# Recurrent and attention layer with a top-4-of-32 expert mixture

A Trainium2 kernel in raw Bass, and a series of changes to it. Each change is traced through the code, then its result is given.

The kernel runs six stages; `stage_e`, the expert mixture, loops over `n_items` items of up to 256 rows, each belonging to one expert. In every item the sync engine streams twelve weight chunks through six `w_st` slots, the scalar and vector engines split each chunk into `w_hi` and `w_lo`, and the tensor engine multiplies them with the gathered rows or with the activations made from them. The gpsimd engine gathers rows from `m.h2_d`, multiplies the gated activations, and scatters the finished `y_rows` to `m.expert_d`. Each engine has its own `Fori` loop, and semaphore counts that grow by a fixed amount per item order writers and readers. `stage_f` then sums four expert rows and the residual for each token.

## The inputs

The reference program's inputs, by name, type and shape:

~~~text
x: float32 [1, 1024, 1024]
ln1_w: float32 [1, 1024]
w_in: float32 [1, 1024, 2568]
conv_w: float32 [1, 4, 512]
conv_b: float32 [1, 512]
w_rg_a: float32 [1, 8, 64, 64]
b_rg_a: float32 [1, 512]
w_rg_i: float32 [1, 8, 64, 64]
b_rg_i: float32 [1, 512]
rg_lambda: float32 [1, 512]
b_forget: float32 [1, 8]
q_norm_w: float32 [1, 64]
k_norm_w: float32 [1, 64]
rec_out_norm_w: float32 [1, 512]
attn_out_norm_w: float32 [1, 512]
w_out: float32 [1, 1024, 1024]
ln2_w: float32 [1, 1024]
w_router: float32 [1, 1024, 32]
b_router: float32 [1, 32]
w_gate_up: float32 [1, 32, 1024, 2048]
b_gate_up: float32 [1, 32, 2048]
w_down: float32 [1, 32, 1024, 1024]
b_down: float32 [1, 32, 1024]
~~~

## The kernel

This version passes the check below. Parts that the changes do not touch are left out, as marked.

~~~python
from contextlib import ExitStack
import concourse.bass as bass
from concourse import mybir
P = 128
D = 1024
S = 1024
T = S // P
KT = D // P
DR = 512
CT = DR // P
H, HD = 8, 64
TAPS = 4
E_, TOPK = 32, 4
CHUNK = 256
NB = CHUNK // P
ITEMS = E_ + TOPK * S // CHUNK
EPS = 1e-6
LIMIT, ALPHA = 7.0, 1.702
F32, F32R, BF16, I32, U32 = (mybir.dt.float32, mybir.dt.float32r, mybir.dt.bfloat16, mybir.dt.int32,
                             mybir.dt.uint32)
ACT = mybir.ActivationFunctionType
ALU = mybir.AluOpType
AX = mybir.AxisListType
KIB = 1024
def f32(ap):
    return ap.bitcast(F32)
class Chain:
    def __init__(self, eng, sem):
        self.eng, self.sem, self.n = eng, sem, 0
# ... lines 30 to 33 left out
def stage_a(nc, m, a):
    with ExitStack() as ctx:
        def at(name, shape, dt, off):
            return nc.alloc_sbuf_tensor_at("A_" + name, shape, dt, offset=m.base + off)
        def sem(name):
            return ctx.enter_context(nc.semaphore("A_" + name))
        def psum(name, shape):
            return ctx.enter_context(nc.psum_tensor("A_" + name, shape, F32))
# ... lines 42 to 106 left out
        NW = 20
# ... lines 108 to 113 left out
        def _(sp):
            for t in range(T):
                sp.dma_start(x_rows[:, t, :], a.x[0, t * P:(t + 1) * P, :]).then_inc(x_in[t], 16)
                if t % 2 == 1 and t < 6:
                    n = t // 2
                    sp.dma_start(w_st[n][:], a.w_in[0, :, col(n):col(n) + P].rearrange("(k p) n -> p k n", p=P)
                                 ).then_inc(w_in_s[n], 16)
            for n in range(3, NW):
                sp.wait_ge(wlo_s, n - 2)
                sp.dma_start(w_st[n % 3][:], a.w_in[0, :, col(n):col(n) + P].rearrange("(k p) n -> p k n", p=P)
                             ).then_inc(w_in_s[n % 3], 16)
        @block.gpsimd
        def _(pool):
            for row, src in ((0, a.ln1_w[0]), (8, a.conv_w[0].rearrange("t c -> (t c)")), (24, a.conv_b[0]),
                             (28, a.b_rg_a[0]), (32, a.b_rg_i[0]), (36, a.rg_lambda[0]),
                             (42, a.rec_out_norm_w[0]), (46, a.attn_out_norm_w[0])):
                n = src.shape[0] // P
                pool.dma_start(prm_rows[row:row + n, :], src.rearrange("(k p) -> k p", p=P)).then_inc(prm_in, 16)
            for row, src in ((40, a.q_norm_w), (41, a.k_norm_w)):
                for half in range(2):
                    pool.dma_start(prm_rows[row:row + 1, half * HD:(half + 1) * HD], src).then_inc(prm_in, 16)
            pool.dma_start(bf[:], a.b_forget[0:1, :].to_broadcast([P, H])).then_inc(prm_in, 16)
            pool.dma_start(wf_st[:], a.w_in[0, :, 5 * DR:5 * DR + H].rearrange("(k p) n -> p k n", p=P)
                           ).then_inc(prm_in, 16)
            step = Chain(pool, pool_step)
            step(pool.memset(m.ident[:], 0.0))
            step(pool.affine_select(out=m.ident[:], in_=m.ident[:], compare_op=ALU.not_equal, fill=1.0, base=0,
                                    pattern=[[-1, P]], channel_multiplier=1))
            step(pool.tensor_copy(m.ident_b[:], m.ident[:]))
            step(pool.memset(m.head_ones[:], 0.0))
            step(pool.memset(m.head_ones[0:HD, 0:HD], 1.0 / HD))
            step(pool.memset(m.head_ones[HD:P, HD:P], 1.0 / HD))
            step(pool.memset(m.rec_ones[:], 1.0 / DR))
            step(pool.memset(m.mask_b[:], 0.0))
            step(pool.affine_select(out=m.mask_b[:], in_=m.mask_b[:], compare_op=ALU.is_ge, fill=-1e30, base=0,
                                    pattern=[[-1, P]], channel_multiplier=1))
            step(pool.memset(u_pad[:, 0:TAPS], 0.0))
            step(pool.memset(wa[:], 0.0))
            step(pool.memset(wi[:], 0.0))
            pool.memset(sm[:, 480:481], 0.0).then_inc(consts, 1)
            for c in range(CT):
                for half in range(2):
                    lo, hi = half * HD, (half + 1) * HD
                    pool.dma_start(wa[lo:hi, c, lo:hi], a.w_rg_a[0, 2 * c + half]).then_inc(wblk_in, 16)
                    pool.dma_start(wi[lo:hi, c, lo:hi], a.w_rg_i[0, 2 * c + half]).then_inc(wblk_in, 16)
        N_PRM = 14 * 16
# ... lines 160 to 162 left out
            def split_hi(n):
                act.wait_ge(w_in_s[n % 3], 16 * (n // 3 + 1))
                if n < 16:
                    if n >= 2:
                        act.wait_ge(proj_s, n - 1)
                    act.activation(w_hi[n % 2][:], w_st[n % 3][:], ACT.Copy).then_inc(whi_s, 1)
                else:
                    if n == 16:
                        act.wait_ge(rec_s, CT)
                    act.activation(v_hi[:, :, (n - 16) * P:(n - 15) * P], w_st[n % 3][:], ACT.Copy).then_inc(whi_s, 1)
# ... lines 173 to 240 left out
        def _(dve):
# ... lines 242 to 247 left out
            def log1p_exp(w, turn):
                e, one, diff, mask, log = (q[:, 0:w] for q in (zexp, zone, zdiff, zmask, zlog))
                dve.wait_ge(lam_exp, turn)
                dve.tensor_scalar(one, e, 1.0, None, ALU.add).then_inc(lam_one, 1)
                dve.wait_ge(lam_one, turn)
                step(dve.tensor_scalar(diff, one, -1.0, None, ALU.add))
# ... lines 254 to 285 left out
            step(dve.tensor_scalar(decay_pos, z[:, 0:CT], 8.0, None, ALU.mult))
            dve.tensor_scalar(decay_neg, z[:, 0:CT], -8.0, None, ALU.mult).then_inc(lam_s, 1)
            dve.wait_ge(fhi_s, 1)
            dve.tensor_tensor(wf_lo[:], wf_st[:], f32(wf_hi[:]), ALU.subtract).then_inc(flo_s, 1)
# ... lines 290 to 425 left out
def stage_b(nc, m, a):
    with ExitStack() as ctx:
        def at(name, shape, dt, off):
            return nc.alloc_sbuf_tensor_at("B_" + name, shape, dt, offset=m.base + off)
        def sem(name):
            return ctx.enter_context(nc.semaphore("B_" + name))
# ... lines 432 to 439 left out
        p_s = [ctx.enter_context(nc.psum_tensor(f"B_p_s{i}", [P, S], F32)) for i in range(2)]
        p_t = ctx.enter_context(nc.psum_tensor("B_p_t", [P, S], F32))
        p_o = [ctx.enter_context(nc.psum_tensor(f"B_p_o{i}", [P, DR], F32)) for i in range(2)]
# ... lines 443 to 448 left out
        NS = len(steps)
        WO_AT = {8 * k + 4: k for k in range(KT)}
        block = ctx.enter_context(nc.Block())
        @block.sync
        def _(sp):
            for k in range(KT):
                if k:
                    sp.wait_ge(wo_lo_s, k)
                sp.dma_start(wo_st[:], a.w_out[0, k * P:(k + 1) * P, :]).then_inc(wo_in, 16)
        @block.tensor
        def _(pe):
# ... lines 460 to 469 left out
            def score(n):
# ... lines 471 to 474 left out
                L = P * (i + 1)
# ... lines 476 to 513 left out
        def _(act):
            for n in range(NS):
                i, h = steps[n]
                L = P * (i + 1)
                act.wait_ge(neg_s, n + 1)
                act.activation(scores[n % 3][:, 0:L], scores[n % 3][:, 0:L], ACT.Exp, bias=neg_top[:, n:n + 1],
                               accum_out=m.row_sum[:, n:n + 1]).then_inc(exp_s, 1)
                if n % 2 == 0:
                    act.wait_ge(turn_mm, n + 1)
                    if n >= 2:
                        act.wait_ge(pv_mm, n - 1)
                    act.activation(probs_t[n % 2][:, 0:L], p_t[:, 0:L], ACT.Copy).then_inc(turn_act, 1)
                if n in WO_AT:
                    k = WO_AT[n]
                    act.wait_ge(wo_in, 16 * (k + 1))
                    act.activation(m.wo_hi[:, k, :], wo_st[:], ACT.Copy).then_inc(wo_hi_s, 1)
        @block.vector
        def _(dve):
# ... lines 532 to 543 left out
            def subtract(n):
                i, h = steps[n]
                L = P * (i + 1)
# ... lines 547 to 552 left out
                dve.wait_ge(score_s, n + 1)
                dve.tensor_scalar(neg_top[:, n:n + 1], top[:, n:n + 1], -1.0, None, ALU.mult).then_inc(neg_s, 1)
            def out_rows(i):
                dve.wait_ge(exp_s, H * (i + 1))
# ... lines 557 to 579 left out
def stage_c(nc, m, a):
    with ExitStack() as ctx:
        def at(name, shape, dt, off):
            return nc.alloc_sbuf_tensor_at("C_" + name, shape, dt, offset=m.base + off)
        def sem(name):
            return ctx.enter_context(nc.semaphore("C_" + name))
# ... lines 586 to 600 left out
        p_m = [ctx.enter_context(nc.psum_tensor(f"C_p_m{i}", [P, 512], F32)) for i in range(2)]
        p_o = [ctx.enter_context(nc.psum_tensor(f"C_p_o{i}", [P, D], F32)) for i in range(2)]
        p_l = ctx.enter_context(nc.psum_tensor("C_p_l", [P, E_], F32))
# ... lines 604 to 613 left out
        def _(sp):
            sp.dma_start(ln2_row[:], a.ln2_w[0:1, :].to_broadcast([P, D])).then_inc(in_s, 16)
            sp.dma_start(w_router[:], a.w_router[0].rearrange("(k p) n -> p k n", p=P)).then_inc(in_s, 16)
            sp.dma_start(br_row[:], a.b_router[0:1, :].to_broadcast([P, E_])).then_inc(in_s, 16)
            for t in range(T + 2):
                if t < T:
                    if t >= 2:
                        sp.wait_ge(x2_s, t - 1)
                    sp.dma_start(x_res[t % 2][:], a.x[0, t * P:(t + 1) * P, :]).then_inc(x_in[t % 2], 16)
                if t >= 2:
                    q = t - 2
                    sp.wait_ge(x2_s, q + 1)
                    sp.dma_start(m.x2_d[q * P:(q + 1) * P, :], x2[q % 2][:]).then_inc(x2_out[q % 2], 16)
                    sp.wait_ge(h2_s, q + 1)
                    sp.dma_start(m.h2_d[q * P:(q + 1) * P, :], h2[q % 2][:]).then_inc(h2_out[q % 2], 16)
            for i in range(2):
                sp.wait_ge(x2_out[i], 16 * (T // 2))
                sp.wait_ge(h2_out[i], 16 * (T // 2))
# ... lines 632 to 670 left out
        def _(dve):
# ... lines 672 to 676 left out
            for t in range(T):
                dve.tensor_scalar(m.att[:, t, :], m.att[:, t, :], att_rs[:, t:t + 1], None, ALU.mult).then_inc(att_n, 1)
            dve.wait_ge(ms_mm, CT)
            for half in range(2):
                r = slice(half * 512, (half + 1) * 512)
                step(dve.tensor_scalar(rec_rs[:, r], p_o[0][:, r], EPS, None, ALU.add))
                dve.reciprocal(rec_rs[:, r], rec_rs[:, r]).then_inc(rs_pre, 1)
            dve.wait_ge(rs_ok, 1)
# ... lines 685 to 716 left out
        def _(pe):
# ... lines 718 to 732 left out
            def project(t):
# ... lines 734 to 739 left out
                for half in range(2):
                    w = slice(half * 512, (half + 1) * 512)
                    for k in range(2 * CT):
                        o_ = p_o[t % 2][:, w]
                        pe.matmul(o_, mix_hi[:, k, r], m.wo_hi[:, k, w], start=k == 0, stop=False)
                        pe.matmul(o_, mix_hi[:, k, r], m.wo_lo[:, k, w], start=False, stop=False)
                        ins = pe.matmul(o_, mix_lo[:, k, r], m.wo_hi[:, k, w], start=False, stop=k == 2 * CT - 1)
                ins.then_inc(out_mm, 1)
            def turn(t):
# ... lines 749 to 775 left out
def stage_d(nc, m, a):
    NI = ITEMS + 1
    SLOTB = NB * NI
    FAR = 8193
    TK = T * TOPK
    with ExitStack() as ctx:
# ... lines 782 to 790 left out
        def sem(name):
            return ctx.enter_context(nc.semaphore("D_" + name))
        top8, idx8 = at("top8", [P, T, 8], F32), at("idx8", [P, T, 8], U32)
        idx_f, ex, esum = at("idx_f", [P, TK], F32), at("ex", [P, T, TOPK], F32), at("esum", [P, T], F32)
        iota_e, iota_lo, iota_hi = at("iota_e", [P, E_], F32), at("iota_lo", [P, P], F32), at("iota_hi", [P, SLOTB], F32)
        row_no = at("row_no", [P, TK], F32)
# ... lines 797 to 807 left out
        p_pos = ctx.enter_context(nc.psum_tensor("D_p_pos", [P, T, E_], F32))
        p_cnt = ctx.enter_context(nc.psum_tensor("D_p_cnt", [P, E_], F32))
        p_tab = ctx.enter_context(nc.psum_tensor("D_p_tab", [P, 2, SLOTB], F32))
        p_b = ctx.enter_context(nc.psum_tensor("D_p_b", [P, 32, E_], F32))
        dve_step, pool_step = sem("dve_step"), sem("pool_step")
        consts, gap_s, ex_s, chosen_s, pos_mm, lo_s, tab_mm = (sem(n) for n in (
            "consts", "gap_s", "ex_s", "chosen_s", "pos_mm", "lo_s", "tab_mm"))
        bias_in, bias_mm, bias_s = sem("bias_in"), sem("bias_mm"), sem("bias_s")
        block = ctx.enter_context(nc.Block())
        @block.sync
        def _(sp):
            sp.dma_start(bgu_rows[:], a.b_gate_up[0]).then_inc(bias_in, 16)
            sp.dma_start(bd_rows[:], a.b_down[0]).then_inc(bias_in, 16)
        @block.gpsimd
        def _(pool):
            step = Chain(pool, pool_step)
            for ap, pattern, base, mult in ((iota_e, [[1, E_]], 0, 0), (iota_lo, [[1, P]], 0, 0),
                                            (iota_hi, [[1, SLOTB]], 0, 0), (row_no, [[P, T], [S, TOPK]], 1, 1),
                                            (iota_i, [[1, NI]], 0, 0)):
                step(pool.iota(ap[:], pattern=pattern, base=base, channel_multiplier=mult,
                               allow_small_or_imprecise_dtypes=True))
            step(pool.memset(ones_b[:], 1.0))
            step(pool.affine_select(out=tri[:], in_=ones_b[:], compare_op=ALU.is_gt, fill=0.0, base=0,
                                    pattern=[[1, P]], channel_multiplier=-1))
            pool.memset(z[:], 0.0).then_inc(consts, 1)
        @block.scalar
        def _(act):
            act.wait_ge(gap_s, 1)
            act.activation(ex[:], ex[:], ACT.Exp).then_inc(ex_s, 1)
            act.wait_ge(bias_mm, 1)
            act.activation(m.bias[:], p_b[:, 0:24, :].rearrange("p j e -> p e j"), ACT.Copy).then_inc(bias_s, 1)
        @block.vector
        def _(dve):
            step = Chain(dve, dve_step)
            for t in range(T):
                step(dve.max(top8[:, t, :], m.logits[:, t, :]))
                step(dve.max_index(idx8[:, t, :], top8[:, t, :], m.logits[:, t, :]))
            dve.tensor_tensor(ex[:], top8[:, :, 0:TOPK], top8[:, :, 0:1].to_broadcast([P, T, TOPK]),
                              ALU.subtract).then_inc(gap_s, 1)
            step(dve.tensor_copy(idx_f[:].rearrange("p (t k) -> p t k", k=TOPK), idx8[:, :, 0:TOPK]))
            dve.wait_ge(consts, 1)
            step(dve.tensor_tensor(picked[:], iota_e[:].unsqueeze(1).to_broadcast([P, TK, E_]),
                                   idx_f[:].unsqueeze(2).to_broadcast([P, TK, E_]), ALU.is_equal))
            step(dve.tensor_reduce(chosen[:], picked[:].rearrange("p (t k) e -> p t e k", k=TOPK), AX.X, ALU.add))
            dve.tensor_copy(chosen_b[:], chosen[:]).then_inc(chosen_s, 1)
            dve.wait_ge(ex_s, 1)
            step(dve.tensor_reduce(esum[:], ex[:], AX.X, ALU.add))
            step(dve.reciprocal(esum[:], esum[:]))
            step(dve.tensor_tensor(ex[:], ex[:], esum[:].unsqueeze(2).to_broadcast([P, T, TOPK]), ALU.mult))
            dve.wait_ge(pos_mm, 2)
            step(dve.tensor_copy(cnt[:], p_cnt[:]))
            step(dve.tensor_scalar(nch[:], cnt[:], 0.0, None, ALU.is_gt))
            for q in range(1, S // CHUNK):
                step(dve.tensor_scalar(part[:], cnt[:], float(q * CHUNK), None, ALU.is_gt))
                step(dve.tensor_tensor(nch[:], nch[:], part[:], ALU.add))
            step(dve.memset(part[:], 1.0))
            step(dve.tensor_tensor_scan(out=end[:], data0=part[:], data1=nch[:], initial=0.0, op0=ALU.mult, op1=ALU.add))
            step(dve.tensor_tensor(first[:], end[:], nch[:], ALU.subtract))
            step(dve.tensor_scalar(first[:], first[:], float(CHUNK), None, ALU.mult))
            step(dve.tensor_tensor(place_in[:], p_pos[:], first[:].unsqueeze(1).to_broadcast([P, T, E_]), ALU.add))
            step(dve.tensor_tensor(slot_of[:].rearrange("p (t k) e -> p t k e", k=TOPK),
                                   picked[:].rearrange("p (t k) e -> p t k e", k=TOPK),
                                   place_in[:].unsqueeze(2).to_broadcast([P, T, TOPK, E_]), ALU.mult))
            step(dve.tensor_reduce(dest[:], slot_of[:], AX.X, ALU.add))
            step(dve.tensor_copy(dest_i[:], dest[:]))
            step(dve.tensor_scalar(lo_i[:], dest_i[:], P - 1, None, ALU.bitwise_and))
            step(dve.tensor_scalar(hi_i[:], dest_i[:], 7, None, ALU.logical_shift_right))
            step(dve.tensor_copy(lo_f[:], lo_i[:]))
            step(dve.tensor_copy(hi_f[:], hi_i[:]))
            ex_q = ex[:].rearrange("p t k -> p (t k)")
            for q in range(TK):
                dve.tensor_scalar(one_lo[:, q, :], iota_lo[:], lo_f[:, q:q + 1], None, ALU.is_equal)
                dve.tensor_scalar(val_hi[:, q, 0, :], iota_hi[:], hi_f[:, q:q + 1], row_no[:, q:q + 1],
                                  ALU.is_equal, ALU.mult)
                dve.tensor_scalar(val_hi[:, q, 1, :], iota_hi[:], hi_f[:, q:q + 1], ex_q[:, q:q + 1],
                                  ALU.is_equal, ALU.mult).then_inc(lo_s, 1)
            step(dve.tensor_tensor(cmp_[:], end[0:1, :].unsqueeze(1).to_broadcast([1, NI, E_]),
                                   iota_i[:].unsqueeze(2).to_broadcast([1, NI, E_]), ALU.is_le))
            step(dve.tensor_reduce(eid[:], cmp_[:], AX.X, ALU.add))
            step(dve.tensor_scalar(eid[:], eid[:], float(E_ - 1), None, ALU.min))
            step(dve.tensor_tensor(cmp_[:], iota_e[0:1, :].unsqueeze(1).to_broadcast([1, NI, E_]),
                                   eid[:].unsqueeze(2).to_broadcast([1, NI, E_]), ALU.is_equal))
# ... lines 890 to 904 left out
            step(dve.tensor_copy(ids_i[:], ids_f[:]))
            step(dve.tensor_scalar(ids_i[:], ids_i[:], S - 1, None, ALU.bitwise_and))
            step(dve.tensor_copy(ids_f[:], ids_i[:]))
            step(dve.tensor_tensor(ids_f[:], ids_f[:], far[:], ALU.add))
            step(dve.tensor_copy(m.rows_in[:], ids_f[:]))
        @block.tensor
        def _(pe):
            pe.wait_ge(bias_in, 32)
            for j in range(24):
                src = bgu_rows[:, j * P:(j + 1) * P] if j < 16 else bd_rows[:, (j - 16) * P:(j - 15) * P]
                ins = pe.transpose(p_b[:, j, :], src, m.ident[0:E_, 0:E_])
            ins.then_inc(bias_mm, 1)
            pe.wait_ge(consts, 1)
            pe.wait_ge(chosen_s, 1)
            for t in range(T):
                ins = pe.matmul(p_pos[:, t, :], tri[:], chosen_b[:, t, :], start=True, stop=t == 0)
                for s_ in range(t):
                    ins = pe.matmul(p_pos[:, t, :], ones_b[:], chosen_b[:, s_, :], start=False, stop=s_ == t - 1)
            ins.then_inc(pos_mm, 1)
            for t in range(T):
                ins = pe.matmul(p_cnt[:], ones_b[:], chosen_b[:, t, :], start=t == 0, stop=t == T - 1)
            ins.then_inc(pos_mm, 1)
            for q in range(TK):
                pe.wait_ge(lo_s, q + 1)
                ins = pe.matmul(p_tab[:].rearrange("p a b -> p (a b)"), one_lo[:, q, :],
                                val_hi[:, q, :, :].rearrange("p a b -> p (a b)"), start=q == 0, stop=q == TK - 1)
            ins.then_inc(tab_mm, 1)
WIDTHS = (128, 160, 192, 256)
def stage_e(nc, m, a):
    NC = 12
    CW = 256
    ST, RI = 6, 4
    NP = 4
    with ExitStack() as ctx:
        def at(name, shape, dt, off):
            return nc.alloc_sbuf_tensor_at("E_" + name, shape, dt, offset=m.base + off)
        def sem(name):
            return ctx.enter_context(nc.semaphore("E_" + name))
        w_st = [at(f"w_st{i}", [P, KT, CW], F32, 8 * KIB * i) for i in range(ST)]
        w_hi = [at(f"w_hi{i}", [P, KT, CW], F32R, (48 + 8 * i) * KIB) for i in range(RI)]
        w_lo = [at(f"w_lo{i}", [P, KT, CW], F32R, (80 + 8 * i) * KIB) for i in range(RI)]
        x_hi, x_lo = (at(n, [P, KT, CHUNK], F32R, (112 + 8 * i) * KIB) for i, n in enumerate(("x_hi", "x_lo")))
        a_hi, a_lo = (at(n, [P, KT, CHUNK], F32R, (128 + 8 * i) * KIB) for i, n in enumerate(("a_hi", "a_lo")))
        rows = at("rows", [P, NB, D], F32, 144 * KIB)
        y_t = at("y_t", [P, KT, CHUNK], F32, 152 * KIB)
        y_rows = at("y_rows", [P, NB, D], F32, 160 * KIB)
        gate, sig, up = ([at(f"{n}{i}", [P, 2, CHUNK], F32, (168 + 4 * q + 2 * i) * KIB) for i in range(2)]
                         for q, n in enumerate(("gate", "sig", "up")))
        bias = at("bias", [P, 24], F32, 180 * KIB)
        gates = at("gates", [P, NB], F32, 180 * KIB + 128)
        idx_in = at("idx_in", [P, NB], U32, 180 * KIB + 192)
        idx_out = at("idx_out", [P, NB], U32, 180 * KIB + 256)
        p_g, p_u, p_d, p_t = ([ctx.enter_context(nc.psum_tensor(f"E_{n}{i}", [P, 2, 256], F32)) for i in range(2)]
                              for n in ("p_g", "p_u", "p_d", "p_t"))
        w_in = [sem(f"w_in{i}") for i in range(ST)]
        hi_s, lo_s, chunk_mm = sem("hi_s"), sem("lo_s"), sem("chunk_mm")
        gate_s, up_s, yt_s, y_rows_s = sem("gate_s"), sem("up_s"), sem("yt_s"), sem("y_rows_s")
        FREE = 2
        sig_s, clip_s, prod_s, act_s = sem("sig_s"), sem("clip_s"), sem("prod_s"), sem("act_s")
        a_hi_s, a_lo_s = sem("a_hi_s"), sem("a_lo_s")
        x_mm, x_hi_s, x_lo_s, y_mm = sem("x_mm"), sem("x_hi_s"), sem("x_lo_s"), sem("y_mm")
        gathered, scattered = sem("gathered"), sem("scattered")
        bias_s, gates_s, idx_s = sem("bias_s"), sem("gates_s"), sem("idx_s")
        cleared, gone_s = sem("cleared"), sem("gone_s")
        def by_width(eng, n, body):
            def pick(ws):
                if len(ws) == 1:
                    body(ws[0])
                    return
                with eng.If(n <= ws[0]):
                    body(ws[0])
                with eng.Else():
                    pick(ws[1:])
            pick(WIDTHS)
        def item(eng, i, field, hi):
            return eng.value_load(m.items[0:1, bass.ds(i, 1), field], min_val=0, max_val=hi)
        def count(eng):
            return eng.value_load(m.n_items[0:1, 0:1], min_val=1, max_val=ITEMS - 1)
        block = ctx.enter_context(nc.Block())
        @block.sync
        def _(sp):
            def load(e, c):
                if c < 8:
                    j, up_half = c // 2, c % 2
                    src = a.w_gate_up[0][bass.ds(e, 1), :, up_half * D + j * CW:up_half * D + (j + 1) * CW]
                else:
                    src = a.w_down[0][bass.ds(e, 1), :, (c - 8) * CW:(c - 7) * CW]
                sp.dma_start(w_st[c % ST][:], src.rearrange("o (k p) n -> p (o k) n", p=P)).then_inc(w_in[c % ST], 16)
            n_items = count(sp)
            e0 = item(sp, 0, 0, E_ - 1)
            for c in range(ST):
                load(e0, c)
            with sp.Fori(0, n_items) as i:
                e = item(sp, i, 0, E_ - 1)
                e_next = item(sp, i + 1, 0, E_ - 1)
                for c in range(NC):
                    sp.wait_ge(lo_s, NC * i + c + 1)
                    load(e if c + ST < NC else e_next, (c + ST) % NC)
            for s_ in range(ST):
                sp.wait_ge(w_in[s_], 16 * (2 * n_items + 1))
            sp.sem_inc(gone_s, 1)
        @block.gpsimd
        def _(pool):
            pool.memset(rows[:], 0.0).then_inc(cleared, 1)
            pool.wait_ge(cleared, 1)
            pool.memset(y_rows[:], 0.0).then_inc(cleared, 1)
            pool.wait_ge(cleared, 2)
            for s_ in (gate_s, up_s, yt_s, y_rows_s):
                pool.memset(y_t[:], 0.0).then_inc(s_, FREE)
                pool.wait_ge(s_, FREE)
            def gather(i, k):
                pool.tensor_copy(idx_in[:], m.rows_in[:, bass.ds(i * NB, NB)]).then_inc(idx_s, 1)
                pool.wait_ge(idx_s, k)
                pool.sem_inc(gone_s, 1)
                for b in range(NB):
                    pool.indirect_dma_start(rows[:, b, :], None, m.h2_d, bass.IndirectOffsetOnAxis(ap=idx_in[:, b:b + 1], axis=0),
                                            bounds_check=token_max, oob_is_err=False).then_inc(gathered, 16)
            n_items = count(pool)
            token_max, row_max = pool.to_reg(S - 1), pool.to_reg(TOPK * S - 1)
            gather(0, 1)
            pool.wait_ge(x_mm, NP)
            pool.wait_ge(gathered, 16 * NB)
            gather(1, 2)
            with pool.Fori(0, n_items) as i:
                n = item(pool, i, 1, CHUNK)
                def products(w):
                    for j in range(NP):
                        pool.wait_ge(sig_s, NP * i + j + 1)
                        pool.tensor_tensor(sig[j % 2][:, :, 0:w], gate[j % 2][:, :, 0:w], sig[j % 2][:, :, 0:w],
                                           ALU.mult).then_inc(prod_s, 1)
                        pool.wait_ge(prod_s, NP * i + j + 1)
                        pool.wait_ge(clip_s, NP * i + j + 1)
                        pool.tensor_tensor(up[j % 2][:, :, 0:w], up[j % 2][:, :, 0:w], sig[j % 2][:, :, 0:w],
                                           ALU.mult).then_inc(act_s, 1)
                by_width(pool, n, products)
                pool.wait_ge(x_mm, NP * (i + 2))
                pool.wait_ge(gathered, 16 * NB * (i + 2))
                gather(i + 2, 2 * i + 3)
                pool.wait_ge(scattered, 16 * NB * i)
                pool.tensor_copy(idx_out[:], m.rows_out[:, bass.ds(i * NB, NB)]).then_inc(idx_s, 1)
                pool.wait_ge(idx_s, 2 * i + 4)
                pool.wait_ge(y_rows_s, FREE + NP * (i + 1))
                pool.sem_inc(gone_s, 1)
                for b in range(NB):
                    pool.indirect_dma_start(m.expert_d, bass.IndirectOffsetOnAxis(ap=idx_out[:, b:b + 1], axis=0),
                                            y_rows[:, b, :], None, bounds_check=row_max,
                                            oob_is_err=False).then_inc(scattered, 16)
            pool.wait_ge(gathered, 16 * NB * (n_items + 2))
            pool.wait_ge(scattered, 16 * NB * n_items)
            pool.sem_inc(gone_s, 1)
        @block.scalar
        def _(act):
            def split_hi(c):
                act.activation(w_hi[c % RI][:], w_st[c % ST][:], ACT.Copy).then_inc(hi_s, 1)
            def x_part(i, g):
                act.wait_ge(x_mm, NP * i + g + 1)
                act.activation(x_hi[:, 4 * (g % 2):4 * (g % 2) + 4, (g // 2) * P:(g // 2 + 1) * P],
                               p_t[g % 2][:].rearrange("p a (b n) -> p (a b) n", n=P), ACT.Copy).then_inc(x_hi_s, 1)
            n_items = count(act)
            for c in range(RI):
                act.wait_ge(w_in[c], 16)
                split_hi(c)
            for g in range(NP):
                x_part(0, g)
            with act.Fori(0, n_items) as i:
                n = item(act, i, 1, CHUNK)
                act.wait_ge(y_rows_s, FREE + NP * i)
                act.activation(gates[:], m.gates[:, bass.ds(i * NB, NB)], ACT.Copy).then_inc(gates_s, 1)
                def body(w):
                    def sigmoid(j):
                        act.wait_ge(gate_s, FREE + NP * i + j + 1)
                        act.activation(sig[j % 2][:, :, 0:w], gate[j % 2][:, :, 0:w], ACT.Sigmoid, scale=ALPHA
                                       ).then_inc(sig_s, 1)
                    def act_hi(j):
                        act.wait_ge(act_s, NP * i + j + 1)
                        act.activation(a_hi[:, 2 * j:2 * j + 2, 0:w], up[j % 2][:, :, 0:w], ACT.Copy).then_inc(a_hi_s, 1)
                    def y_part(j):
                        act.wait_ge(y_mm, NP * i + j + 1)
                        if j == 0:
                            act.wait_ge(scattered, 16 * NB * i)
                            act.wait_ge(gates_s, i + 1)
                        nb = -(-w // P)
                        for b in range(nb):
                            ins = act.activation(y_rows[:, b, j * CW:(j + 1) * CW], p_t[j % 2][:, b, :], ACT.Copy,
                                                 scale=gates[:, b:b + 1])
                        ins.then_inc(y_rows_s, 1)
                    for c in range(NC):
                        cc = c + RI
                        if c in (1, 3, 5, 7):
                            sigmoid(c // 2)
                        if c == 7:
                            act_hi(3)
                        act.wait_ge(chunk_mm, NC * i + c + 1)
                        act.wait_ge(w_in[cc % ST], 16 * (2 * i + cc // ST + 1))
                        split_hi(cc)
                        if c in (1, 3, 5):
                            act_hi(c // 2)
                        if c == 7:
                            x_part(i + 1, 0)
                            x_part(i + 1, 1)
                        if c == 8:
                            x_part(i + 1, 2)
                            x_part(i + 1, 3)
                        if c >= 10:
                            y_part(c - 10)
                    y_part(2)
                    y_part(3)
                by_width(act, n, body)
        @block.vector
        def _(dve):
            def split_lo(k, c):
                dve.wait_ge(hi_s, k)
                dve.tensor_tensor(w_lo[c % RI][:], w_st[c % ST][:], f32(w_hi[c % RI][:]), ALU.subtract).then_inc(lo_s, 1)
            def x_part(i, g):
                dve.wait_ge(x_hi_s, NP * i + g + 1)
                r = (slice(None), slice(4 * (g % 2), 4 * (g % 2) + 4), slice((g // 2) * P, (g // 2 + 1) * P))
                dve.tensor_tensor(x_lo[r], p_t[g % 2][:].rearrange("p a (b n) -> p (a b) n", n=P), f32(x_hi[r]),
                                  ALU.subtract).then_inc(x_lo_s, 1)
            n_items = count(dve)
            for c in range(RI):
                split_lo(c + 1, c)
            for g in range(NP):
                x_part(0, g)
            with dve.Fori(0, n_items) as i:
                e = item(dve, i, 0, E_ - 1)
                n = item(dve, i, 1, CHUNK)
                dve.wait_ge(yt_s, FREE + NP * i)
                dve.tensor_copy(bias[:], m.bias[:, bass.ds(e, 1), :].rearrange("p o j -> p (o j)")).then_inc(bias_s, 1)
                def body(w):
                    def clip_gate(j):
                        if j == 0:
                            dve.wait_ge(bias_s, i + 1)
                        dve.wait_ge(chunk_mm, NC * i + 2 * j + 1)
                        for h in range(2):
                            ins = dve.tensor_scalar(gate[j % 2][:, h, 0:w], p_g[j % 2][:, h, 0:w],
                                                    bias[:, 2 * j + h:2 * j + h + 1], LIMIT, ALU.add, ALU.min)
                        ins.then_inc(gate_s, 1)
                    def clip_up(j):
                        dve.wait_ge(chunk_mm, NC * i + 2 * j + 2)
                        for h in range(2):
                            ins = dve.tensor_scalar(up[j % 2][:, h, 0:w], p_u[j % 2][:, h, 0:w],
                                                    bias[:, 8 + 2 * j + h:9 + 2 * j + h], LIMIT, ALU.add, ALU.min)
                        ins.then_inc(up_s, 1)
                        dve.wait_ge(up_s, FREE + NP * i + j + 1)
                        dve.tensor_scalar(up[j % 2][:, :, 0:w], up[j % 2][:, :, 0:w], -LIMIT, 1.0, ALU.max, ALU.add
                                          ).then_inc(clip_s, 1)
                    def act_lo(j):
                        dve.wait_ge(a_hi_s, NP * i + j + 1)
                        dve.tensor_tensor(a_lo[:, 2 * j:2 * j + 2, 0:w], up[j % 2][:, :, 0:w],
                                          f32(a_hi[:, 2 * j:2 * j + 2, 0:w]), ALU.subtract).then_inc(a_lo_s, 1)
                    def y_part(j):
                        dve.wait_ge(chunk_mm, NC * i + 8 + j + 1)
                        for h in range(2):
                            ins = dve.tensor_scalar(y_t[:, 2 * j + h, 0:w], p_d[j % 2][:, h, 0:w],
                                                    bias[:, 16 + 2 * j + h:17 + 2 * j + h], None, ALU.add)
                        ins.then_inc(yt_s, 1)
                    for c in range(NC):
                        if c < 8 and c % 2 == 0:
                            clip_gate(c // 2)
                        if c < 8 and c % 2 == 1:
                            clip_up(c // 2)
                        if c == 7:
                            act_lo(3)
                        if c >= 8:
                            y_part(c - 8)
                        split_lo(NC * i + c + RI + 1, c + RI)
                        if c in (1, 3, 5):
                            act_lo(c // 2)
                        if c == 7:
                            x_part(i + 1, 0)
                            x_part(i + 1, 1)
                        if c == 8:
                            x_part(i + 1, 2)
                            x_part(i + 1, 3)
                by_width(dve, n, body)
        @block.tensor
        def _(pe):
            def turn_rows(i, g, free):
                if g == 0:
                    pe.wait_ge(gathered, 16 * NB * (i + 1))
                free()
                for q in range(4):
# ... lines 1187 to 1190 left out
            n_items = count(pe)
            for g in range(NP):
                turn_rows(0, g, lambda: pe.wait_ge(x_lo_s, g - 1) if g >= 2 else None)
            with pe.Fori(0, n_items) as i:
                n = item(pe, i, 1, CHUNK)
                def body(w):
                    def chunk(c, banks, xh, xl, k0=0, k1=KT, first=True, last=True):
                        for h in range(2):
                            for k in range(k0, k1):
                                o_ = banks[:, h, 0:w]
                                wh = w_hi[c % RI][:, k, h * P:(h + 1) * P]
                                wl = w_lo[c % RI][:, k, h * P:(h + 1) * P]
                                pe.matmul(o_, wh, xh[:, k, 0:w], start=first and h == 0 and k == 0, stop=False,
                                          skip_group_check=True)
                                pe.matmul(o_, wh, xl[:, k, 0:w], start=False, stop=False, skip_group_check=True)
                                ins = pe.matmul(o_, wl, xh[:, k, 0:w], start=False, stop=k == KT - 1,
                                                skip_group_check=True)
                        if last:
                            ins.then_inc(chunk_mm, 1)
                    def turn_y(j):
                        pe.wait_ge(yt_s, FREE + NP * i + j + 1)
                        if j < 2:
                            pe.wait_ge(x_lo_s, NP * (i + 1) + 3 + j)
                        else:
                            pe.wait_ge(y_rows_s, FREE + NP * i + j - 1)
                        for b in range(-(-w // P)):
                            for h in range(2):
                                ins = pe.transpose(p_t[j % 2][:, b, h * P:(h + 1) * P],
                                                   y_t[:, 2 * j + h, b * P:(b + 1) * P], m.ident[:])
                        ins.then_inc(y_mm, 1)
                    pe.wait_ge(x_lo_s, NP * (i + 1))
                    for c in range(8):
                        j = c // 2
                        pe.wait_ge(lo_s, NC * i + c + 1)
                        pe.wait_ge(gate_s if c % 2 == 0 else up_s, NP * i + j + 1)
                        chunk(c, (p_g if c % 2 == 0 else p_u)[j % 2], x_hi, x_lo)
                    for g in range(2):
                        turn_rows(i + 1, g, lambda: pe.wait_ge(y_rows_s, NP * i + 1 + g))
                    for j in range(4):
                        c = 8 + j
                        pe.wait_ge(lo_s, NC * i + c + 1)
                        pe.wait_ge(yt_s, NP * i + j + 1)
                        if j == 0:
                            pe.wait_ge(a_lo_s, NP * i + 3)
                            chunk(c, p_d[0], a_hi, a_lo, 0, 6, True, False)
                            pe.wait_ge(a_lo_s, NP * i + 4)
                            chunk(c, p_d[0], a_hi, a_lo, 6, KT, False, True)
                            for g in range(2, 4):
                                turn_rows(i + 1, g, lambda: pe.wait_ge(x_lo_s, NP * (i + 1) + g - 1))
                        else:
                            chunk(c, p_d[j % 2], a_hi, a_lo)
# ... lines 1242 to 1246 left out
def stage_f(nc, m, a):
    with ExitStack() as ctx:
        R = 3
        def at(name, shape, dt, off):
            return nc.alloc_sbuf_tensor_at("F_" + name, shape, dt, offset=m.base + off)
        def sem(name):
            return ctx.enter_context(nc.semaphore("F_" + name))
        part = [at(f"part{i}", [P, TOPK + 1, D], F32, 20 * KIB * i) for i in range(R)]
        loaded = [sem(f"loaded{i}") for i in range(R)]
        stored = [sem(f"stored{i}") for i in range(R)]
# ... lines 1257 to 1259 left out
        def _(sp):
            for t in range(T):
                r = slice(t * P, (t + 1) * P)
                if t >= R:
                    sp.wait_ge(stored[t % R], 16 * (t // R))
                sp.dma_start(part[t % R][:, 0:TOPK, :], m.expert_d.rearrange("(k s) d -> s k d", k=TOPK)[r]
                             ).then_inc(loaded[t % R], 16)
                sp.dma_start(part[t % R][:, TOPK, :], m.x2_d[r, :]).then_inc(loaded[t % R], 16)
        @block.scalar
        def _(act):
            for t in range(T):
                act.wait_ge(sum_s, t + 1)
                act.dma_start(a.out[0, t * P:(t + 1) * P, :], part[t % R][:, 0, :]).then_inc(stored[t % R], 16)
            for i in range(R):
                act.wait_ge(stored[i], 16 * len(range(i, T, R)))
        @block.vector
        def _(dve):
            step = Chain(dve, step_s)
            for t in range(T):
                q = part[t % R]
                dve.wait_ge(loaded[t % R], 32 * (t // R + 1))
                step(dve.tensor_tensor(q[:, 0:2, :], q[:, 0:2, :], q[:, 2:4, :], ALU.add))
                step(dve.tensor_tensor(q[:, 0, :], q[:, 0, :], q[:, 1, :], ALU.add))
                dve.tensor_tensor(q[:, 0, :], q[:, 0, :], q[:, 4, :], ALU.add).then_inc(sum_s, 1)
class Memory:
    pass
def build(nc, a, stages="ABCDEF"):
    m = Memory()
    m.base = -(-nc.sbuf_base // 64) * 64
    def at(name, shape, dt, off):
        return nc.alloc_sbuf_tensor_at(name, shape, dt, offset=m.base + off)
# ... lines 1291 to 1305 left out
    m.x2_d = nc.dram_tensor("x2_rows", (S, D), F32).ap()
    m.expert_d = nc.dram_tensor("expert_rows", (TOPK * S, D), F32).ap()
    m.h2_d = nc.dram_tensor("h2_rows", (S, D), F32).ap()
    NI = ITEMS + 1
# ... lines 1310 to 1331 left out
_INS = ["x", "ln1_w", "w_in", "conv_w", "conv_b", "w_rg_a", "b_rg_a", "w_rg_i", "b_rg_i", "rg_lambda", "b_forget",
        "q_norm_w", "k_norm_w", "rec_out_norm_w", "attn_out_norm_w", "w_out", "ln2_w", "w_router", "b_router",
        "w_gate_up", "b_gate_up", "w_down", "b_down"]
def kernel(**inputs):
    import numpy as np
    import concourse.bacc as bacc
    from concourse.bass_utils import run_bass_kernel_spmd
    nc = bacc.Bacc("TRN2", target_bir_lowering=False, num_devices=1)
    arrays, args = {}, Memory()
    for name in _INS:
        v = np.ascontiguousarray(inputs[name])
        arrays[f"in_{name}"] = v
        args.__dict__[name] = nc.dram_tensor(f"in_{name}", v.shape, mybir.dt.from_np(v.dtype), kind="ExternalInput").ap()
    args.out = nc.dram_tensor("out", (1, S, D), F32, kind="ExternalOutput").ap()
# ... lines 1346 to 1349 left out
~~~

## The check

Each version is built for the chip and then run in the instruction-level simulator with its race detector on. The run must end, and the outputs must be finite and agree with the reference within bounds. A version can fail by a data race (a PSUM bank conflict among them), a semaphore race, a deadlock, NaN or inf, wrong values, a read of memory that it has not written, or a refusal by the build. The simulator fills memory that was never written with NaN and refuses most reads of bytes that still belong to an earlier tile.

## Change 1, to the kernel above

~~~diff
--- before.py
+++ after.py
@@ -965,7 +965,7 @@
         x_mm, x_hi_s, x_lo_s, y_mm = sem("x_mm"), sem("x_hi_s"), sem("x_lo_s"), sem("y_mm")
         gathered, scattered = sem("gathered"), sem("scattered")
         bias_s, gates_s, idx_s = sem("bias_s"), sem("gates_s"), sem("idx_s")
-        cleared, gone_s = sem("cleared"), sem("gone_s")
+        cleared = sem("cleared")
         def by_width(eng, n, body):
             def pick(ws):
                 if len(ws) == 1:
@@ -1002,7 +1002,6 @@
                     load(e if c + ST < NC else e_next, (c + ST) % NC)
             for s_ in range(ST):
                 sp.wait_ge(w_in[s_], 16 * (2 * n_items + 1))
-            sp.sem_inc(gone_s, 1)
         @block.gpsimd
         def _(pool):
             pool.memset(rows[:], 0.0).then_inc(cleared, 1)
@@ -1015,12 +1014,10 @@
             def gather(i, k):
                 pool.tensor_copy(idx_in[:], m.rows_in[:, bass.ds(i * NB, NB)]).then_inc(idx_s, 1)
                 pool.wait_ge(idx_s, k)
-                pool.sem_inc(gone_s, 1)
                 for b in range(NB):
                     pool.indirect_dma_start(rows[:, b, :], None, m.h2_d, bass.IndirectOffsetOnAxis(ap=idx_in[:, b:b + 1], axis=0),
-                                            bounds_check=token_max, oob_is_err=False).then_inc(gathered, 16)
+                                            bounds_check=S - 1, oob_is_err=False).then_inc(gathered, 16)
             n_items = count(pool)
-            token_max, row_max = pool.to_reg(S - 1), pool.to_reg(TOPK * S - 1)
             gather(0, 1)
             pool.wait_ge(x_mm, NP)
             pool.wait_ge(gathered, 16 * NB)
@@ -1044,14 +1041,12 @@
                 pool.tensor_copy(idx_out[:], m.rows_out[:, bass.ds(i * NB, NB)]).then_inc(idx_s, 1)
                 pool.wait_ge(idx_s, 2 * i + 4)
                 pool.wait_ge(y_rows_s, FREE + NP * (i + 1))
-                pool.sem_inc(gone_s, 1)
                 for b in range(NB):
                     pool.indirect_dma_start(m.expert_d, bass.IndirectOffsetOnAxis(ap=idx_out[:, b:b + 1], axis=0),
-                                            y_rows[:, b, :], None, bounds_check=row_max,
+                                            y_rows[:, b, :], None, bounds_check=TOPK * S - 1,
                                             oob_is_err=False).then_inc(scattered, 16)
             pool.wait_ge(gathered, 16 * NB * (n_items + 2))
             pool.wait_ge(scattered, 16 * NB * n_items)
-            pool.sem_inc(gone_s, 1)
         @block.scalar
         def _(act):
             def split_hi(c):
@@ -1068,7 +1063,6 @@
                 x_part(0, g)
             with act.Fori(0, n_items) as i:
                 n = item(act, i, 1, CHUNK)
-                act.wait_ge(y_rows_s, FREE + NP * i)
                 act.activation(gates[:], m.gates[:, bass.ds(i * NB, NB)], ACT.Copy).then_inc(gates_s, 1)
                 def body(w):
                     def sigmoid(j):
@@ -1128,12 +1122,10 @@
             with dve.Fori(0, n_items) as i:
                 e = item(dve, i, 0, E_ - 1)
                 n = item(dve, i, 1, CHUNK)
-                dve.wait_ge(yt_s, FREE + NP * i)
                 dve.tensor_copy(bias[:], m.bias[:, bass.ds(e, 1), :].rearrange("p o j -> p (o j)")).then_inc(bias_s, 1)
+                dve.wait_ge(bias_s, i + 1)
                 def body(w):
                     def clip_gate(j):
-                        if j == 0:
-                            dve.wait_ge(bias_s, i + 1)
                         dve.wait_ge(chunk_mm, NC * i + 2 * j + 1)
                         for h in range(2):
                             ins = dve.tensor_scalar(gate[j % 2][:, h, 0:w], p_g[j % 2][:, h, 0:w],
~~~

The change deletes `gone_s` with its increments, passes literal bounds to both indirect DMAs, drops the waits before the `gates` and `bias` copies, and moves the `bias_s` wait ahead of `body`. Two things are to be checked: whether the closing waits on `w_in`, `gathered` and `scattered` hold stage end without a following instruction, and whether `gates` and `bias` are rewritten only after the previous item's reads.

Each `w_in[s_]` receives one load before the loop and two per item, so `16 * (2 * n_items + 1)` counts them all. `gathered` gets 32 from each of `n_items + 2` gathers and `scattered` 32 per item, which the last gpsimd waits demand in full. A sequencer stops at a wait with or without an instruction behind it, so stage end holds.

`y_part(3)` reads `gates[:, b:b + 1]` as `scale`; the next item begins by writing `gates`. The last scalar wait before that write is `y_mm` at `NP * i + 4`, ahead of the read itself, and `turn_y(3)` had waited for `y_rows_s` only through `y_part(1)`. The Trainium skill, page "ScalarE: Activation LUTs", has back-to-back ACTIVATEs overlapping, so queue order does not finish the read before the write.

`bias` has the same gap against `y_part(2)` and `y_part(3)`. In an item of at most 128 rows `gates` is met first: behind `split_hi(15)` the scalar engine has three 256-column copies, the vector engine a 2,048-column `split_lo`.

Verdict: it fails with a data race.

Result: the version failed with a data race.

~~~text
RaceCondition: Single-core race (core 0)
WRITE(E_gates_5491) without proper synchronization with prior op READ(E_gates_5491) which is Activation instruction #311, but this WRITE is only synchronized with Activation instructions through #309.
Prior Instruction I-6138 : ACT Activation wait:S[E_y_mm]>=R[Activation_tmp_6038] out=[dt.float32@E_y_rows_5483_set+768:[[2048, 128], [1, 256]]] in=[dt.float32@E_p_t1_set:[[512, 128], [1, 256]], 0, dt.float32@E_gates_5491_set:[[2, 128], [1, 1]], 0] func=ActivationFunctionType.Copy  update:S[E_y_rows_s]++1
Current Instruction I-6002 : ACT Activation out=[dt.float32@E_gates_5491_set:[[2, 128], [1, 2]]] in=[dt.float32@gates_66_set:R[Activation_tmp_6000][[98, 128], [1, 2]], 0, 1, 0] func=ActivationFunctionType.Copy  update:S[E_gates_s]++1
~~~

## Change 2, to the kernel above

~~~diff
--- before.py
+++ after.py
@@ -1002,7 +1002,6 @@
                     load(e if c + ST < NC else e_next, (c + ST) % NC)
             for s_ in range(ST):
                 sp.wait_ge(w_in[s_], 16 * (2 * n_items + 1))
-            sp.sem_inc(gone_s, 1)
         @block.gpsimd
         def _(pool):
             pool.memset(rows[:], 0.0).then_inc(cleared, 1)
@@ -1044,10 +1043,9 @@
                 pool.tensor_copy(idx_out[:], m.rows_out[:, bass.ds(i * NB, NB)]).then_inc(idx_s, 1)
                 pool.wait_ge(idx_s, 2 * i + 4)
                 pool.wait_ge(y_rows_s, FREE + NP * (i + 1))
-                pool.sem_inc(gone_s, 1)
                 for b in range(NB):
                     pool.indirect_dma_start(m.expert_d, bass.IndirectOffsetOnAxis(ap=idx_out[:, b:b + 1], axis=0),
-                                            y_rows[:, b, :], None, bounds_check=row_max,
+                                            y_rows[:, b, :], None, bounds_check=TOPK * S - 1,
                                             oob_is_err=False).then_inc(scattered, 16)
             pool.wait_ge(gathered, 16 * NB * (n_items + 2))
             pool.wait_ge(scattered, 16 * NB * n_items)
~~~

The change deletes the `gone_s` increments that close the sync program and precede the scatter, and gives the scatter the literal bound `TOPK * S - 1` instead of `row_max`. Two things are to be checked: whether the `w_in` waits, now last in the sync program, keep stage end behind the final loads, and whether the scatter starts only after `idx_out` and `y_rows` are complete.

`load` adds 16 to `w_in[c % ST]`. The six loads before `Fori` give each slot one, and the twelve per item give each slot two, so `16 * (2 * n_items + 1)` is every load issued, the prefetch past the last item included. The waits are part of the sync program, whose sequencer stays at them on any smaller count. The stage therefore cannot close while a load still writes the 48 KiB of `w_st`, which `part` covers in `stage_f`.

`idx_s` gains two before the loop and two per item, the second of them from the copy into `idx_out`, so `pool.wait_ge(idx_s, 2 * i + 4)` returns on that finished copy. `y_rows_s` starts at `FREE` = 2 and gains one per `y_part`, so `FREE + NP * (i + 1)` is the fourth quarter of `y_rows`. Both waits precede the scatter in the gpsimd program; the deleted `sem_inc` stood behind them and only added to `gone_s`. The literal is 4 * 1024 - 1 = 4095, the value `row_max` holds.

Verdict: it passes the check.

Result: the version passed the check.

## Change 3, to the kernel above

~~~diff
--- before.py
+++ after.py
@@ -1002,7 +1002,7 @@
                     load(e if c + ST < NC else e_next, (c + ST) % NC)
             for s_ in range(ST):
                 sp.wait_ge(w_in[s_], 16 * (2 * n_items + 1))
-            sp.sem_inc(gone_s, 1)
+            sp.wait_ge(lo_s, RI)
         @block.gpsimd
         def _(pool):
             pool.memset(rows[:], 0.0).then_inc(cleared, 1)
@@ -1015,7 +1015,6 @@
             def gather(i, k):
                 pool.tensor_copy(idx_in[:], m.rows_in[:, bass.ds(i * NB, NB)]).then_inc(idx_s, 1)
                 pool.wait_ge(idx_s, k)
-                pool.sem_inc(gone_s, 1)
                 for b in range(NB):
                     pool.indirect_dma_start(rows[:, b, :], None, m.h2_d, bass.IndirectOffsetOnAxis(ap=idx_in[:, b:b + 1], axis=0),
                                             bounds_check=token_max, oob_is_err=False).then_inc(gathered, 16)
@@ -1044,14 +1043,12 @@
                 pool.tensor_copy(idx_out[:], m.rows_out[:, bass.ds(i * NB, NB)]).then_inc(idx_s, 1)
                 pool.wait_ge(idx_s, 2 * i + 4)
                 pool.wait_ge(y_rows_s, FREE + NP * (i + 1))
-                pool.sem_inc(gone_s, 1)
                 for b in range(NB):
                     pool.indirect_dma_start(m.expert_d, bass.IndirectOffsetOnAxis(ap=idx_out[:, b:b + 1], axis=0),
                                             y_rows[:, b, :], None, bounds_check=row_max,
                                             oob_is_err=False).then_inc(scattered, 16)
             pool.wait_ge(gathered, 16 * NB * (n_items + 2))
             pool.wait_ge(scattered, 16 * NB * n_items)
-            pool.sem_inc(gone_s, 1)
         @block.scalar
         def _(act):
             def split_hi(c):
~~~

The change deletes every `gone_s` increment and ends the sync program with a wait for `lo_s` to reach `RI`. Two things are to be checked: whether the final waits on `gathered` and `scattered` hold the gpsimd program until its DMAs land with nothing after them, and whether the sync program's `w_in` waits take effect and its `lo_s` wait is always satisfied.

`gather` runs twice before `Fori` and once per item, with `NB` = 2 DMAs of 16 each, so `gathered` totals 32 * (n_items + 2). The scatter adds 32 per item to `scattered`. The closing gpsimd waits ask for exactly these totals, and the sequencer stays at them until the last DMA has landed. Inside the program, `pool.wait_ge(idx_s, k)` still precedes the gather's DMAs, and `pool.wait_ge(y_rows_s, FREE + NP * (i + 1))` the scatter's, so the deleted increments carried no order there.

Each `w_st` slot takes one load before the loop and two per item, which `16 * (2 * n_items + 1)` counts; the sync program passes these waits slot by slot before it comes to `lo_s`. `lo_s` gains 4 from the vector engine's first `split_lo` calls and 12 per item. The last load was itself issued behind `lo_s` at 12 * `n_items`, and `count` returns at least 1, so the semaphore already stands at 12 or more. The wait for `RI` = 4 is met.

Verdict: it passes the check.

Result: the version passed the check.

## Change 4, on top of change 2

~~~diff
--- before.py
+++ after.py
@@ -1002,6 +1002,7 @@
                     load(e if c + ST < NC else e_next, (c + ST) % NC)
             for s_ in range(ST):
                 sp.wait_ge(w_in[s_], 16 * (2 * n_items + 1))
+            sp.sem_inc(gone_s, 1)
         @block.gpsimd
         def _(pool):
             pool.memset(rows[:], 0.0).then_inc(cleared, 1)
@@ -1014,12 +1015,10 @@
             def gather(i, k):
                 pool.tensor_copy(idx_in[:], m.rows_in[:, bass.ds(i * NB, NB)]).then_inc(idx_s, 1)
                 pool.wait_ge(idx_s, k)
-                pool.sem_inc(gone_s, 1)
                 for b in range(NB):
                     pool.indirect_dma_start(rows[:, b, :], None, m.h2_d, bass.IndirectOffsetOnAxis(ap=idx_in[:, b:b + 1], axis=0),
-                                            bounds_check=token_max, oob_is_err=False).then_inc(gathered, 16)
+                                            bounds_check=S - 1, oob_is_err=False).then_inc(gathered, 16)
             n_items = count(pool)
-            token_max, row_max = pool.to_reg(S - 1), pool.to_reg(TOPK * S - 1)
             gather(0, 1)
             pool.wait_ge(x_mm, NP)
             pool.wait_ge(gathered, 16 * NB)
~~~

The change restores the closing `gone_s` increment in the sync program, deletes the one in `gather`, and replaces the `token_max` register with the literal `S - 1`, removing both `to_reg` registers. Two things are to be checked: whether the gather reads `idx_in` only after its `idx_s` wait is met, and whether the literal gives the gather a valid bound both before and inside `Fori`.

`gather(i, k)` copies into `idx_in` with `.then_inc(idx_s, 1)` and then waits for `idx_s` at `k`. The two calls before the loop use 1 and 2; inside, the call uses `2 * i + 3` and the `idx_out` copy takes `2 * i + 4`. So `k` is always the count that this very copy brings. The indirect DMAs come next in the same program and find `idx_in` complete. The next copy into it stands behind `gathered` at 32 * (i + 2), every gather issued so far, so indices in use are not overwritten. The deleted `sem_inc` only added to `gone_s`.

`S - 1` is 1023, the number `token_max` held. It is a constant handed over at each call, so `gather(0, 1)`, `gather(1, 2)` and the call inside `Fori` all get the same bound without a register set beforehand. In the version it starts from, the scatter already uses `TOPK * S - 1`, so neither name is needed once the `to_reg` line is gone. The restored sync increment follows the `w_in` waits and moves nothing ahead of them.

Verdict: it passes the check.

Result: the version passed the check.

## Change 5, on top of change 4

~~~diff
--- before.py
+++ after.py
@@ -965,7 +965,7 @@
         x_mm, x_hi_s, x_lo_s, y_mm = sem("x_mm"), sem("x_hi_s"), sem("x_lo_s"), sem("y_mm")
         gathered, scattered = sem("gathered"), sem("scattered")
         bias_s, gates_s, idx_s = sem("bias_s"), sem("gates_s"), sem("idx_s")
-        cleared, gone_s = sem("cleared"), sem("gone_s")
+        cleared = sem("cleared")
         def by_width(eng, n, body):
             def pick(ws):
                 if len(ws) == 1:
@@ -1002,7 +1002,6 @@
                     load(e if c + ST < NC else e_next, (c + ST) % NC)
             for s_ in range(ST):
                 sp.wait_ge(w_in[s_], 16 * (2 * n_items + 1))
-            sp.sem_inc(gone_s, 1)
         @block.gpsimd
         def _(pool):
             pool.memset(rows[:], 0.0).then_inc(cleared, 1)
@@ -1048,7 +1047,6 @@
                                             oob_is_err=False).then_inc(scattered, 16)
             pool.wait_ge(gathered, 16 * NB * (n_items + 2))
             pool.wait_ge(scattered, 16 * NB * n_items)
-            pool.sem_inc(gone_s, 1)
         @block.scalar
         def _(act):
             def split_hi(c):
@@ -1125,12 +1123,10 @@
             with dve.Fori(0, n_items) as i:
                 e = item(dve, i, 0, E_ - 1)
                 n = item(dve, i, 1, CHUNK)
-                dve.wait_ge(yt_s, FREE + NP * i)
                 dve.tensor_copy(bias[:], m.bias[:, bass.ds(e, 1), :].rearrange("p o j -> p (o j)")).then_inc(bias_s, 1)
+                dve.wait_ge(bias_s, i + 1)
                 def body(w):
                     def clip_gate(j):
-                        if j == 0:
-                            dve.wait_ge(bias_s, i + 1)
                         dve.wait_ge(chunk_mm, NC * i + 2 * j + 1)
                         for h in range(2):
                             ins = dve.tensor_scalar(gate[j % 2][:, h, 0:w], p_g[j % 2][:, h, 0:w],
~~~

The change deletes `gone_s` and its last two increments, drops the `yt_s` wait before the `bias` copy, and moves the `bias_s` wait from `clip_gate` to just after that copy. Two things are to be checked: whether the closing waits on `w_in`, `gathered` and `scattered` hold their programs as final instructions, and whether `bias` is rewritten only after the previous item's `y_part` reads.

The sync program ends by asking each `w_in[s_]` for `16 * (2 * n_items + 1)`: one load before the loop, two per item. The gpsimd program ends by asking `gathered` for 32 from each of `n_items + 2` gathers and `scattered` for 32 per item. These are full totals, and a sequencer stops at a wait even with nothing behind it, so both programs hold.

`y_part(2)` reads `bias` columns 20 and 21, and the next item copies over all 24. Chunk 11, the last that the vector program waits for, began after `yt_s` reached `NP * i + 4`, which is `FREE + NP * i + 2`: only `y_part(0)` and `y_part(1)`. The last `split_lo` waits for `split_hi(15)`, itself behind that chunk. The moved `bias_s` wait follows the write, so no semaphore orders the copy after the read.

A chip would not be harmed, since that `split_lo` of 2,048 columns lies between; the Trainium skill, page "VectorE: DVE Perf Modes", says one intervening instruction removes even a read-after-write hazard. The race detector's rule is broken.

Verdict: it fails with a data race.

Result: the version failed with a data race.

~~~text
RaceCondition: Single-core race (core 0)
WRITE(E_bias_5490) without proper synchronization with prior op READ(E_bias_5490) which is DVE instruction #695, but this WRITE is only synchronized with DVE instructions through #693.
Prior Instruction I-6757 : DVE TensorScalarPtr wait:S[E_chunk_mm]>=R[DVE_tmp_6707] out=[dt.float32@E_y_t_5482_set+1024:[[2048, 128], [1, 128]]] in=[dt.float32@E_p_d0_set:[[512, 128], [1, 128]], dt.float32@E_bias_5490_set+20:[[24, 128], [1, 1]]] op0=AluOpType.add reverse0=False op1=AluOpType.bypass reverse1=False apply_transpose=False is_tensor_scalar_addr=False is_scalar_tensor_tensor=False is_tensor_tensor_scan=False negate_second_output=False 
[cut]
~~~

## Change 6, to the kernel above

This one passes the check and is taken as given; a later change starts from it.

~~~diff
--- before.py
+++ after.py
@@ -1051,7 +1051,6 @@
                                             oob_is_err=False).then_inc(scattered, 16)
             pool.wait_ge(gathered, 16 * NB * (n_items + 2))
             pool.wait_ge(scattered, 16 * NB * n_items)
-            pool.sem_inc(gone_s, 1)
         @block.scalar
         def _(act):
             def split_hi(c):
~~~

## Change 7, to the kernel above

~~~diff
--- before.py
+++ after.py
@@ -1002,7 +1002,6 @@
                     load(e if c + ST < NC else e_next, (c + ST) % NC)
             for s_ in range(ST):
                 sp.wait_ge(w_in[s_], 16 * (2 * n_items + 1))
-            sp.sem_inc(gone_s, 1)
         @block.gpsimd
         def _(pool):
             pool.memset(rows[:], 0.0).then_inc(cleared, 1)
@@ -1128,12 +1127,10 @@
             with dve.Fori(0, n_items) as i:
                 e = item(dve, i, 0, E_ - 1)
                 n = item(dve, i, 1, CHUNK)
-                dve.wait_ge(yt_s, FREE + NP * i)
                 dve.tensor_copy(bias[:], m.bias[:, bass.ds(e, 1), :].rearrange("p o j -> p (o j)")).then_inc(bias_s, 1)
+                dve.wait_ge(bias_s, i + 1)
                 def body(w):
                     def clip_gate(j):
-                        if j == 0:
-                            dve.wait_ge(bias_s, i + 1)
                         dve.wait_ge(chunk_mm, NC * i + 2 * j + 1)
                         for h in range(2):
                             ins = dve.tensor_scalar(gate[j % 2][:, h, 0:w], p_g[j % 2][:, h, 0:w],
~~~

The change deletes the `gone_s` increment that ends the sync program, drops the vector engine's `yt_s` wait before the `bias` copy, and moves the `bias_s` wait from `clip_gate` to after that copy. Two things are to be checked: whether `bias` is rewritten only after the previous item's `y_part` reads, and whether the closing `w_in` waits hold the sync program until the last loads land.

In item `i` the vector engine's `y_part(2)` and `y_part(3)` read `bias` columns 20 to 23, and item `i + 1` begins by copying over all 24. The last `chunk_mm` wait ahead of that copy is `NC * i + 12`. Chunk 11 was released by `yt_s` at `NP * i + 4`; with `FREE` = 2 from the memset, that stands for two completions of the item, `y_part(0)` and `y_part(1)`. The following `split_lo` waits on `hi_s` from `split_hi(15)`, which waited for the same chunk. No vector wait ahead of the copy covers `y_part(2)`, and `dve.wait_ge(bias_s, i + 1)` comes only after the write.

Each `w_in[s_]` gets one load before the loop and two per item, so the sync program's closing waits for `16 * (2 * n_items + 1)` cover every load and hold its end.

On a chip the `split_lo` of 2,048 columns runs between the reads and the copy on a strict FIFO queue, so no value would be harmed. The race detector requires a wait that covers the read or an explicit drain here, and the write to `bias` races with the read in `y_part(2)`.

Verdict: it fails with a data race.

Result: the version failed with a data race.

~~~text
RaceCondition: Single-core race (core 0)
WRITE(E_bias_5490) without proper synchronization with prior op READ(E_bias_5490) which is DVE instruction #695, but this WRITE is only synchronized with DVE instructions through #693.
Prior Instruction I-6750 : DVE TensorScalarPtr wait:S[E_chunk_mm]>=R[DVE_tmp_6700] out=[dt.float32@E_y_t_5482_set+1024:[[2048, 128], [1, 128]]] in=[dt.float32@E_p_d0_set:[[512, 128], [1, 128]], dt.float32@E_bias_5490_set+20:[[24, 128], [1, 1]]] op0=AluOpType.add reverse0=False op1=AluOpType.bypass reverse1=False apply_transpose=False is_tensor_scalar_addr=False is_scalar_tensor_tensor=False is_tensor_tensor_scan=False negate_second_output=False 
[cut]
~~~

## Change 8, on top of change 6

~~~diff
--- before.py
+++ after.py
@@ -1002,7 +1002,6 @@
                     load(e if c + ST < NC else e_next, (c + ST) % NC)
             for s_ in range(ST):
                 sp.wait_ge(w_in[s_], 16 * (2 * n_items + 1))
-            sp.sem_inc(gone_s, 1)
         @block.gpsimd
         def _(pool):
             pool.memset(rows[:], 0.0).then_inc(cleared, 1)
@@ -1127,12 +1126,10 @@
             with dve.Fori(0, n_items) as i:
                 e = item(dve, i, 0, E_ - 1)
                 n = item(dve, i, 1, CHUNK)
-                dve.wait_ge(yt_s, FREE + NP * i)
                 dve.tensor_copy(bias[:], m.bias[:, bass.ds(e, 1), :].rearrange("p o j -> p (o j)")).then_inc(bias_s, 1)
+                dve.wait_ge(bias_s, i + 1)
                 def body(w):
                     def clip_gate(j):
-                        if j == 0:
-                            dve.wait_ge(bias_s, i + 1)
                         dve.wait_ge(chunk_mm, NC * i + 2 * j + 1)
                         for h in range(2):
                             ins = dve.tensor_scalar(gate[j % 2][:, h, 0:w], p_g[j % 2][:, h, 0:w],
~~~

The change deletes the `gone_s` increment that ends the sync program, drops the `yt_s` wait before the `bias` copy, and places the `bias_s` wait directly after that copy. Two things are to be checked: whether the sync and gpsimd programs, both now ending in waits, stay held until their DMAs land, and whether each `bias` copy follows the previous item's last read of `bias`.

The sync program's last waits ask each `w_in[s_]` for `16 * (2 * n_items + 1)`, and each slot takes 1 + 2 * n_items loads of 16. The gpsimd program's last waits ask for 32 * (n_items + 2) on `gathered` and 32 * n_items on `scattered`, the totals of its gathers and scatters. A sequencer stays at an unmet wait, so both programs end after their DMAs.

The vector engine copies into `bias` at the top of each item. In the item before, `y_part(2)` at c = 10 and `y_part(3)` at c = 11 read columns 20 to 23. `y_part(3)` waits for chunk 11, which the tensor engine started on `yt_s` at `NP * i + 4`: `FREE` = 2, four per earlier item, and two for `y_part(0)` and `y_part(1)`. `split_hi(15)`, which releases the closing `split_lo`, waits for the same chunk. The read in `y_part(2)` is covered by no vector wait ahead of the copy, and the `bias_s` wait stands behind the write.

That 2,048-column `split_lo` separates them on a chip, so only the race detector's rule is broken.

Verdict: it fails with a data race.

Result: the version failed with a data race.

~~~text
RaceCondition: Single-core race (core 0)
WRITE(E_bias_5490) without proper synchronization with prior op READ(E_bias_5490) which is DVE instruction #695, but this WRITE is only synchronized with DVE instructions through #693.
Prior Instruction I-6749 : DVE TensorScalarPtr wait:S[E_chunk_mm]>=R[DVE_tmp_6699] out=[dt.float32@E_y_t_5482_set+1024:[[2048, 128], [1, 128]]] in=[dt.float32@E_p_d0_set:[[512, 128], [1, 128]], dt.float32@E_bias_5490_set+20:[[24, 128], [1, 1]]] op0=AluOpType.add reverse0=False op1=AluOpType.bypass reverse1=False apply_transpose=False is_tensor_scalar_addr=False is_scalar_tensor_tensor=False is_tensor_tensor_scan=False negate_second_output=False 
[cut]
~~~
